# Regrouping the experts into nine units of mixed width, with two late units instead of three and a faster DMA estimate in the static plan

A Trainium2 kernel in Tile, reviewed for correctness before it was run.

## The reference

~~~python
import math
import jax, jax.numpy as jnp
from jax import lax
import numpy as np
D_MODEL = 1024
BATCH = 1
SEQ = 256
DEPTH = 1
PLE_DIM = 256
EPS = 1e-6
FOX_HEADS = 8
FOX_HEAD_DIM = 64
FOX_BLOCK = 128
FOX_WIDTH = FOX_HEADS * FOX_HEAD_DIM
GDN_HEADS = 4
GDN_HEAD_DIM = 128
GDN_CONV = 4
GDN_CHUNK = 64
GDN_WIDTH = GDN_HEADS * GDN_HEAD_DIM
N_GROUPS = 4
EXPERTS_PER_GROUP = 8
N_EXPERTS = N_GROUPS * EXPERTS_PER_GROUP
TOP_K_IN_GROUP = 2
EXPERT_FF = 256
IN_SPLITS = (FOX_WIDTH, FOX_WIDTH, FOX_WIDTH, FOX_HEADS, 3 * GDN_WIDTH, GDN_HEADS, GDN_HEADS, GDN_WIDTH, D_MODEL, D_MODEL)
IN_WIDTH = 3 * FOX_WIDTH + FOX_HEADS + 4 * GDN_WIDTH + 2 * GDN_HEADS + 2 * D_MODEL
kernel_name = 'hybrid_fox_gdn_hmoe_block'
def rmsnorm(x, g):
    xf = x.astype(jnp.float32)
    y = xf * lax.rsqrt(jnp.mean(xf * xf, axis=-1, keepdims=True) + EPS)
    return (y * g.astype(jnp.float32)).astype(x.dtype)
def l2norm(x):
    xf = x.astype(jnp.float32)
    return xf * lax.rsqrt(jnp.sum(xf * xf, axis=-1, keepdims=True) + EPS)
def _split_columns(z, sizes):
    parts, start = [], 0
    for n in sizes:
        parts.append(z[..., start:start + n])
        start += n
    return parts
def _heads(t, n):
    return t.reshape(t.shape[:-1] + (n, -1))
def forgetting_attention(q, k, v, f_logit, b_forget):
    log_f = jax.nn.log_sigmoid(f_logit.astype(jnp.float32) + b_forget.astype(jnp.float32))
    cum = jnp.transpose(jnp.cumsum(log_f, axis=1), (0, 2, 1))
    scale = FOX_HEAD_DIM ** -0.5
    seq = q.shape[1]
    outs = []
    for blk in range(seq // FOX_BLOCK):
        lo, hi = blk * FOX_BLOCK, (blk + 1) * FOX_BLOCK
        s = jnp.einsum('bqhd,bkhd->bhqk', q[:, lo:hi], k[:, :hi], preferred_element_type=jnp.float32) * scale
        s = s + cum[:, :, lo:hi, None] - cum[:, :, None, :hi]
        causal = jnp.arange(hi)[None, :] <= (lo + jnp.arange(FOX_BLOCK))[:, None]
        pr = jax.nn.softmax(jnp.where(causal, s, -jnp.inf), axis=-1)
        outs.append(jnp.einsum('bhqk,bkhd->bqhd', pr.astype(v.dtype), v[:, :hi]))
    return jnp.concatenate(outs, axis=1)
def causal_depthwise_conv(x, w):
    c = x.shape[-1]
    return lax.conv_general_dilated(x, w[:, None, :].astype(x.dtype), window_strides=(1,),
                                    padding=[(GDN_CONV - 1, 0)],
                                    dimension_numbers=('NWC', 'WIO', 'NWC'),
                                    feature_group_count=c)
def gated_delta_rule(q, k, v, g, beta):
    bsz, seq, nh, dk = q.shape
    dv = v.shape[-1]
    C = GDN_CHUNK
    n = seq // C
    def chunks(t):
        t = t.reshape((bsz, n, C, nh) + t.shape[3:])
        return jnp.moveaxis(t, (1, 3), (0, 2))
    qc, kc, vc = chunks(q), chunks(k), chunks(v)
    bc = chunks(beta)
    gc = jnp.cumsum(chunks(g), axis=-1)
    idx = jnp.arange(C)
    lower = idx[:, None] >= idx[None, :]
    strict = idx[:, None] > idx[None, :]
    decay = jnp.exp(jnp.where(lower, gc[..., :, None] - gc[..., None, :], -jnp.inf))
    kb = kc * bc[..., None]
    lmat = jnp.where(strict, jnp.einsum('nbhid,nbhjd->nbhij', kb, kc) * decay, 0.0)
    amat = lmat + jnp.eye(C, dtype=jnp.float32)
    rhs = jnp.concatenate([vc * bc[..., None], kb * jnp.exp(gc)[..., None]], axis=-1)
    sol = lax.linalg.triangular_solve(amat, rhs, left_side=True, lower=True, unit_diagonal=True)
    u, w = sol[..., :dv], sol[..., dv:]
    intra = jnp.einsum('nbhid,nbhjd->nbhij', qc, kc) * decay
    q_dec = qc * jnp.exp(gc)[..., None]
    k_dec = kc * jnp.exp(gc[..., -1:] - gc)[..., None]
    g_last = jnp.exp(gc[..., -1])
    def step(state, xs):
        q_i, k_i, u_i, w_i, a_i, g_i = xs
        v_new = u_i - jnp.einsum('bhcd,bhde->bhce', w_i, state)
        o = jnp.einsum('bhcd,bhde->bhce', q_i, state) + jnp.einsum('bhij,bhje->bhie', a_i, v_new)
        state = state * g_i[..., None, None] + jnp.einsum('bhcd,bhce->bhde', k_i, v_new)
        return state, o
    state0 = jnp.zeros((bsz, nh, dk, dv), jnp.float32)
    _, o = lax.scan(step, state0, (q_dec, k_dec, u, w, intra, g_last))
    return jnp.moveaxis(o, (0, 2), (1, 3)).reshape(bsz, seq, nh, dv)
def hybrid_mixer(h, w_in, b_forget, conv_w, a_log, dt_bias, g_onorm, w_o_fox, w_o_delta, w_out):
    f32 = jnp.float32
    z = h @ w_in
    fq, fk, fv, ff, qkv, da, db, dz, gate_fox, gate_delta = _split_columns(z, IN_SPLITS)
    y_fox = forgetting_attention(_heads(fq, FOX_HEADS), _heads(fk, FOX_HEADS), _heads(fv, FOX_HEADS), ff, b_forget)
    y_fox = y_fox.reshape(h.shape[:-1] + (FOX_WIDTH,)) @ w_o_fox
    qkv = jax.nn.silu(causal_depthwise_conv(qkv, conv_w)).astype(f32)
    dq, dk, dv = _split_columns(qkv, (GDN_WIDTH, GDN_WIDTH, GDN_WIDTH))
    q = l2norm(_heads(dq, GDN_HEADS)) * GDN_HEAD_DIM ** -0.5
    k = l2norm(_heads(dk, GDN_HEADS))
    v = _heads(dv, GDN_HEADS)
    beta = jax.nn.sigmoid(db.astype(f32))
    g = -jnp.exp(a_log.astype(f32)) * jax.nn.softplus(da.astype(f32) + dt_bias.astype(f32))
    o = gated_delta_rule(q, k, v, g, beta)
    o = rmsnorm(o, g_onorm) * jax.nn.silu(_heads(dz, GDN_HEADS).astype(f32))
    y_delta = o.reshape(h.shape[:-1] + (GDN_WIDTH,)).astype(h.dtype) @ w_o_delta
    merged = jax.nn.sigmoid(gate_fox) * y_fox + jax.nn.sigmoid(gate_delta) * y_delta
    return merged @ w_out
def hierarchical_moe(h, w_group, b_group, w_router, b_router, w_gate, w_up, w_down):
    f32 = jnp.float32
    bsz, seq, d = h.shape
    t = h.reshape(-1, d)
    gl = (t @ w_group).astype(f32) + b_group.astype(f32)
    pg = jax.nn.softmax(gl, axis=-1)
    g_sel = jnp.argmax(gl, axis=-1)
    p_sel = jnp.take_along_axis(pg, g_sel[:, None], axis=-1)
    el = ((t @ w_router).astype(f32) + b_router.astype(f32)).reshape(-1, N_GROUPS, EXPERTS_PER_GROUP)
    el = jnp.take_along_axis(el, g_sel[:, None, None], axis=1)[:, 0]
    pe = jax.nn.softmax(el, axis=-1)
    top_p, top_i = lax.top_k(pe, TOP_K_IN_GROUP)
    top_p = top_p / jnp.sum(top_p, axis=-1, keepdims=True)
    w_grp = jnp.sum(jax.nn.one_hot(top_i, EXPERTS_PER_GROUP, dtype=f32) * top_p[..., None], axis=1)
    gate = (jax.nn.one_hot(g_sel, N_GROUPS, dtype=f32)[:, :, None] * (p_sel * w_grp)[:, None, :]).reshape(-1, N_EXPERTS)
    gate = gate.astype(t.dtype)
    out = jnp.zeros_like(t)
    for e in range(N_EXPERTS):
        hid = jax.nn.silu(t @ w_gate[e]) * (t @ w_up[e])
        out = out + gate[:, e:e + 1] * (hid @ w_down[e])
    return out.reshape(bsz, seq, d)
def setup_inputs(seed: int = 0) -> dict:
    key = jax.random.key(seed)
    ks = jax.random.split(key, 24)
    f32 = jnp.float32
    L = DEPTH
    def nrm(k, shape, fan_in):
        return jax.random.normal(k, shape, f32) * fan_in ** -0.5
    def gain(k, shape):
        return 1.0 + 0.02 * jax.random.normal(k, shape, f32)
    dt = jnp.exp(jax.random.uniform(ks[7], (L, GDN_HEADS), f32, minval=math.log(1e-3), maxval=math.log(1e-1)))
    return {
        'x': jax.random.normal(ks[0], (BATCH, SEQ, D_MODEL), f32),
        'p': jax.random.normal(ks[1], (L, BATCH, SEQ, PLE_DIM), f32),
        'g_mix': gain(ks[2], (L, D_MODEL)),
        'w_in': nrm(ks[3], (L, D_MODEL, IN_WIDTH), D_MODEL),
        'b_forget': jax.random.uniform(ks[4], (L, FOX_HEADS), f32, minval=1.0, maxval=6.0),
        'conv_w': nrm(ks[5], (L, GDN_CONV, 3 * GDN_WIDTH), GDN_CONV),
        'a_log': jnp.log(jax.random.uniform(ks[6], (L, GDN_HEADS), f32, minval=1.0, maxval=16.0)),
        'dt_bias': dt + jnp.log(-jnp.expm1(-dt)),
        'g_onorm': gain(ks[8], (L, GDN_HEAD_DIM)),
        'w_o_fox': nrm(ks[9], (L, FOX_WIDTH, D_MODEL), FOX_WIDTH),
        'w_o_delta': nrm(ks[10], (L, GDN_WIDTH, D_MODEL), GDN_WIDTH),
        'w_out': nrm(ks[11], (L, D_MODEL, D_MODEL), D_MODEL),
        'g_ffn': gain(ks[12], (L, D_MODEL)),
        'w_group': nrm(ks[13], (L, D_MODEL, N_GROUPS), D_MODEL),
        'b_group': 0.01 * jax.random.normal(ks[14], (L, N_GROUPS), f32),
        'w_router': nrm(ks[15], (L, D_MODEL, N_EXPERTS), D_MODEL),
        'b_router': 0.01 * jax.random.normal(ks[16], (L, N_EXPERTS), f32),
        'w_gate': nrm(ks[17], (L, N_EXPERTS, D_MODEL, EXPERT_FF), D_MODEL),
        'w_up': nrm(ks[18], (L, N_EXPERTS, D_MODEL, EXPERT_FF), D_MODEL),
        'w_down': nrm(ks[19], (L, N_EXPERTS, EXPERT_FF, D_MODEL), EXPERT_FF),
        'g_ple': gain(ks[20], (L, D_MODEL)),
        'w_ple_gate': nrm(ks[21], (L, D_MODEL, D_MODEL), D_MODEL),
        'w_ple_proj': nrm(ks[22], (L, PLE_DIM, D_MODEL), PLE_DIM),
        'g_final': gain(ks[23], (D_MODEL,)),
    }
def reference(x, p, g_mix, w_in, b_forget, conv_w, a_log, dt_bias, g_onorm, w_o_fox, w_o_delta, w_out,
              g_ffn, w_group, b_group, w_router, b_router, w_gate, w_up, w_down,
              g_ple, w_ple_gate, w_ple_proj, g_final):
    for i in range(DEPTH):
        h = rmsnorm(x, g_mix[i])
        x = x + hybrid_mixer(h, w_in[i], b_forget[i], conv_w[i], a_log[i], dt_bias[i], g_onorm[i],
                             w_o_fox[i], w_o_delta[i], w_out[i])
        x = x + hierarchical_moe(rmsnorm(x, g_ffn[i]), w_group[i], b_group[i], w_router[i], b_router[i],
                                 w_gate[i], w_up[i], w_down[i])
        ple_gate = jax.nn.sigmoid(rmsnorm(x, g_ple[i]) @ w_ple_gate[i])
        x = x + ple_gate * (p[i] @ w_ple_proj[i])
    return rmsnorm(x, g_final)
_drawn_inputs = setup_inputs
def setup_inputs(seed=0):
    import zlib
    import numpy as np
    out = dict(_drawn_inputs(seed))
    spreads = {}
    factors = {'g_onorm': 4.485,
     'b_group': 15.056,
     'b_router': 3.624,
     'g_ple': 61.006,
     'g_final': 8.428,
     'g_ffn': 3.518}
    for name, (base, spread) in spreads.items():
        noise = np.random.default_rng([zlib.crc32(name.encode()), seed]).standard_normal(out[name].shape)
        drawn = base * np.exp(spread * noise) if base else spread * noise
        out[name] = __import__('jax').numpy.asarray(drawn.astype(out[name].dtype))
    for name, factor in factors.items():
        out[name] = (out[name] * factor).astype(out[name].dtype)
    return out
~~~

## The kernel before

This version passed the check below.

Parts that the change does not touch are left out, as marked.

~~~python
import concourse.bass as bass
import concourse.tile as tile
from concourse import mybir
import math
from contextlib import ExitStack
F32 = mybir.dt.float32
F32R = mybir.dt.float32r
BF = mybir.dt.bfloat16
I32 = mybir.dt.int32
AF = mybir.ActivationFunctionType
OP = mybir.AluOpType
AX = mybir.AxisListType
PSUM = bass.MemoryType.PSUM
EPS = 1e-6
BIG = 1e30
D = 1024
T = 256
E = 32
CAP = 64
NSTAY, NWIDE = 6, 8
UNITS = [list(range(e, e + 2)) for e in range(0, NWIDE, 2)] + [list(range(e, e + 4)) for e in range(NWIDE, E, 4)]
NU = len(UNITS)
WPG = (7, "g")
UE, UL = NU - 3, NU - 1
FEW = 16
FIRST = UNITS[UE - 1][0]
PIECES = [(0, 2), (2, 3), (3, 4)]
HALVES = [(0, 2), (2, 4)]
def pieces_of(u):
    return PIECES if u[-1] == E - 1 else HALVES
_KEEP = [("ident", 128), ("g_mix", 8), ("before", 128), ("g_ffn", 8), ("g_rt", 8), ("g_ple", 8),
         ("b_rt", 36), ("w_rt", 288), ("slots", CAP), ("first", E), ("lead", 4), ("base", 33), ("places", 34)]
_MIX = [("upper", 128), ("mD", 128), ("mDT", 128), ("lv", 160), ("conv", 48), ("g_on", 1),
        ("b12", 12), ("sg12", 12), ("a_log", 4), ("w_sm", 128)]
def _cols(spec):
    at, n = {}, 0
    for name, w in spec:
        at[name] = (n, n + w)
        n += w
    return at, n
KEEP, NKEEP = _cols(_KEEP)
MIX, NMIX = _cols(_MIX)
IN_TILES = [f"{n}{i}" for n, c in (("k", 2), ("fk", 2), ("fq", 2), ("fv", 2), ("v", 2), ("q", 2), ("gf", 4), ("dz", 2),
                                   ("gd", 4)) for i in range(c)]
IN_COL = {"k": 2056, "v": 2568, "q": 1544, "fk": 512, "fq": 0, "fv": 1024, "gf": 3600, "dz": 3088, "gd": 4624}
class Timed:
# ... lines 47 to 54 left out
    def cost(self, op, a):
# ... lines 56 to 58 left out
        if self.key == "P":
            if op == "transpose":
                return 0.11
            if a[2].dtype == F32:
                return 0.04 if n <= 36 else max(0.213, n / 600) if a[0].shape[0] == 128 else max(0.06, n / (1060 if a[0].shape[0] == 64 else 2000))
            return max(0.107, n / 2400)
        if self.key == "V" and n < 80:
            return 0.22
        fixed, each = {"S": (0.08, 0.00083), "V": (0.13, 0.00104), "G": (0.15, 0.0025)}[self.key]
        if op in ("tensor_scalar", "tensor_copy") and self.key == "V" and a[1].space != PSUM:
            each *= 0.6
        return fixed + n * each
class Plan:
    HOP = 0.15
    def __init__(self, nc):
        self.free = dict.fromkeys("PSVGD", 0.0)
        self.at = self.end = 0.0
        self.told, self.runs = {}, []
        self.scale, self.bias = {}, 0.0
        self.P, self.S, self.V, self.G = (Timed(self, k, e) for k, e in zip("PSVG", (nc.tensor, nc.scalar, nc.vector,
                                                                                      nc.gpsimd)))
    def spend(self, key, us):
        self.free[key] = max(self.free[key], self.at) + us
        self.end = max(self.end, self.free[key] + self.HOP)
    def load(self, since, nbytes):
        self.free["D"] = max(self.free["D"], since) + nbytes / 360e3
        return self.free["D"] + 2.0
    def tell(self, name, at=None):
        self.told.setdefault(name, []).append(self.end if at is None else at)
    def after(self, name, n=1):
        return lambda: 0.0 if n <= 0 else self.told[name][n - 1] if len(self.told.get(name, ())) >= n else None
    def add(self, gen, dense=False):
        r = [self.end, None, gen, dense]
        if dense:
            self.runs.append(r)
        else:
            self.runs.insert(sum(not q[3] for q in self.runs), r)
    def run(self):
        while self.runs:
            best = None
            for r in self.runs:
                t = r[1]() if r[1] else r[0]
                if t is None:
                    continue
                t = max(t, r[0], self.free["P"] if r[3] else 0.0)
                v = t + (self.bias if r[3] else 0.0)
                if best is None or v < best[2]:
                    best = t, r, v
            assert best, [r[2].__name__ for r in self.runs]
            t, r, _ = best
            self.at = self.end = t
            try:
                r[1] = next(r[2])
# ... lines 112 to 114 left out
class Ring:
    def __init__(self, nc, plan, queue):
        self.nc, self.plan, self.queue, self.free, self.here, self.cap = nc, plan, list(queue), [], {}, 0
        self.index, self.pieces, self.more = None, None, {}
    def add(self, pool, tag, first, last, kept=0):
        self.free += [(pool, f"{tag}{i}", self.plan.end) for i in range(first, last)]
        self.cap += last - first - kept
        self.pump()
    def take(self, dtype):
        pool, tag, at = self.free.pop(0)
        return pool.tile([128, 2048], dtype, name=tag), (pool, tag), at
    def give(self, slot):
        self.free.append(slot + (self.plan.end,))
        self.pump()
    def pump(self):
        while self.queue:
            name, src, k, j = self.queue[0]
            if k < 0 and self.index is None or not (j and j[0]) and not (self.free and len(self.here) < self.cap):
                return
            self.queue.pop(0)
            if j and j[0]:
                (t, slot, _), at = self.here[name], 0.0
            else:
                t, slot, at = self.take(F32)
            i = E + k
            if j is not None:
                a, b = (c * D // 2 for c in j)
                self.rows(t[:, a:b], src, self.pieces[j][:, i - FIRST:i - FIRST + 1])
                at = self.more[name, j] = self.plan.load(at, (b - a) * 512)
                if j[0]:
                    continue
            else:
                if k < 0:
                    self.rows(t, src, self.index[:, i:i + 1])
                elif k == 0:
                    for c in range(0, 2048, 1024):
                        self.nc.sync.dma_start(t[:, c:c + 1024], src[:, c:c + 1024])
                else:
                    (self.nc.gpsimd if name[:3] == "wpg" else self.nc.sync).dma_start(
                        t if k == 1 else t.rearrange("p (k c) -> p k c", k=k), src)
                at = self.plan.load(at, 1 << 20)
            self.here[name] = (t, slot, at)
    def rows(self, out, src, index):
        self.nc.gpsimd.indirect_dma_start(out=out, out_offset=None, in_=src,
# ... lines 159 to 161 left out
    def there(self, *names):
        return lambda: max(self.here[n][2] for n in names) if all(n in self.here for n in names) else None
    def arrived(self, j, *names):
        return lambda: max(self.more[n, j] for n in names) if all((n, j) in self.more for n in names) else None
    def done(self, name):
        self.give(self.here.pop(name)[1])
class Splitter:
# ... lines 169 to 210 left out
    def lower(self, name, j):
        self.ready[name, j][4] = self.plan.end
        if j:
            self.ring.done(name)
    def there(self, name, j, part=1):
        return lambda: self.ready[name, j][3 + part] if (name, j) in self.ready else None
    def get(self, name, j):
# ... lines 218 to 221 left out
def hybrid_block(tc, x, p_t, w_in, w_o_fox, w_o_delta, w_out, w_gate, w_up, w_down, w_ple_gate,
# ... lines 223 to 225 left out
    V, S, P, G = plan.V, plan.S, plan.P, plan.G
# ... lines 227 to 233 left out
    keep = outer.enter_context(tc.tile_pool(name="keep", bufs=1))
    ring_a = outer.enter_context(tc.tile_pool(name="ring_a", bufs=1))
    NA, NQ, NB, NC, NS = 8, 4, 5, 3, 3
# ... lines 237 to 277 left out
    mb = mixb.enter_context(tc.tile_pool(name="mb", bufs=1))
    xt = mb.tile([128, 2, D], F32, name="xt")
    kp = keep.tile([128, NKEEP], F32, name="kp")
# ... lines 281 to 284 left out
    ma = mixa.enter_context(tc.tile_pool(name="ma", bufs=1, side="right"))
    mx = ma.tile([128, NMIX], F32, name="mx")
# ... lines 287 to 297 left out
    ones = keep.tile([128, 128], F32, name="ones")
    G.memset(ones, 1.0)
    pps = ExitStack()
    psp = pps.enter_context(tc.tile_pool(name="psp", bufs=1, space=PSUM))
    BUFS = {"mm": 3, "fx": 2}
    count = {"mm": 0}
    tf = mb.tile([128, 8, T], F32, name="tf")
    td = mb.tile([128, 8, T], F32, name="td")
# ... lines 306 to 309 left out
    def ps_t(tag):
# ... lines 311 to 313 left out
        return psp.tile([128, 512], F32, name=tag, bufs=BUFS.get(tag, 1))
# ... lines 315 to 319 left out
    def rsqrt_steps(items, pool, times=1.0):
        f = -(times * 27 / 1024) ** (1 / 15)
        tmps = [pool.tile([128, y.shape[-1]], F32, name=f"rs_{tag}") for y, _, tag in items]
# ... lines 323 to 353 left out
    hH = ma.tile([128, 8, T], F32R, name="hH")
    hL = ma.tile([128, 8, T], F32R, name="hL")
    xs = td.rearrange("p (t a) c -> p t (a c)", t=2)
    st = keep.tile([128, 2, 4], F32, name="st_mix")
# ... lines 358 to 410 left out
    yf = mb.tile([128, 2048], F32R, name="yf")
    ws2 = yf[:, 0:256].rearrange("p (k c) -> p k c", k=8)
    smT = ma.tile([32, 256], F32, name="smT")
    sm, sm0 = (ma.tile([128, 2, 16], F32, name=n) for n in ("sm", "sm0"))
    a12, e12, u12, v12, l12 = (ma.tile([128, 2, 12], F32, name=n) for n in ("a12", "e12", "u12", "v12", "l12"))
    beta, bh, ng, gc, ed, bw = (ma.tile([128, 2, 4], F32, name=n) for n in ("beta", "bh", "ng", "gc", "ed", "bw"))
    gn = ma.tile([128, 8], F32, name="gn")
    al = ma.tile([128, 4], F32, name="al")
    lf = ma.tile([128, 2, 8], F32, name="lf")
    cumT = td[0:8, 0:2, :]
    slots = [ring_a.tile([128, 2048], F32, name=f"rq{i}") for i in range(NQ)]
    qa, ka = (a[0:66].rearrange("p (h t) -> p h t", h=8) for a in slots[:2])
    identb = ma.tile([128, 128], BF, name="identb")
    causal = ma.tile([128, 128], BF, name="causalb")
    ident32 = ma.tile([128, 1, 32], F32, name="ident32")
# ... lines 426 to 526 left out
    def conv_evac(dst, base):
        def f(c, ps):
            w = conv[:, base + c, :]
            a = ma.tile([128, T], F32, name="cva", bufs=2)
# ... lines 531 to 537 left out
            th = ma.tile([128, T], F32, name="cvt", bufs=2)
# ... lines 539 to 546 left out
    dzs = mb.tile([128, 4, T], F32, name="dzs")
    yfH = yf[:, 0:1024].rearrange("p (h t) -> p h t", h=4)
    yfL = yf[:, 1024:2048].rearrange("p (h t) -> p h t", h=4)
    oH = mb.tile([128, 4, T], F32R, name="oH")
    oL = mb.tile([128, 4, T], F32R, name="oL")
# ... lines 552 to 559 left out
    def fv_evac(c, ps):
        a = ma.tile([128, T], F32, name="cva", bufs=2)
# ... lines 562 to 579 left out
    def dz_evac(c, ps):
        th = ma.tile([128, T], F32, name="cvt", bufs=2)
# ... lines 582 to 588 left out
    def gdn(c):
        cs = slice(c * 128, (c + 1) * 128)
        nm = f"{c}"
        def big(n):
            return ma.tile([128, 4, 128], F32, name=n + nm)
# ... lines 594 to 610 left out
        ss = ma.tile([128, 8], F32, name="ss" + nm)
        l32, b32, x32, y32, z32 = (ma.tile([128, 4, 32], F32, name=f"{n}{nm}") for n in ("l3", "b3", "x3", "y3", "z3"))
# ... lines 613 to 738 left out
        if c == 0:
# ... lines 740 to 749 left out
            s1 = ma.tile([128, 4, 128], F32, name="s1")
# ... lines 751 to 805 left out
    def fox(h2):
# ... lines 807 to 817 left out
        def top(ps):
            m = ma.tile([128, 6], F32, name="fmx", bufs=2)
# ... lines 820 to 822 left out
        def expo(ps, m):
            p = ma.tile([128, 384], F32, name="fpr", bufs=2)
# ... lines 825 to 836 left out
        def back(ps):
            t = ma.tile([128, 384], F32, name="fpt", bufs=2)
# ... lines 839 to 924 left out
    mr = outer.enter_context(tc.tile_pool(name="mr", bufs=1, side="right"))
    xH = mr.tile([128, 2, 8, 128], F32R, name="xx0")
    xL = mr.tile([128, 2, 8, 128], F32R, name="xx1")
    ring.add(mr, "rb", 0, NB)
    g0 = mr.tile([128, 2, 2, 128], F32R, name="G0")
    pps = ExitStack()
    psp = pps.enter_context(tc.tile_pool(name="psp2", bufs=1, space=PSUM))
# ... lines 932 to 949 left out
    lg = keep.tile([128, 2, 36], F32, name="lg")
    st2 = keep.tile([128, 2, 4], F32, name="st2")
    wrt = K("w_rt").rearrange("p (k c) -> p k c", k=8)
    h2T = tf.rearrange("p h t -> p (h t)").rearrange("p (t k q) -> p t k q", t=2, k=8)
    def out_proj():
        for k, ts in [(k, (0, 1)) for k in range(5)] + [(k, (t,)) for t in range(2) for k in range(5, 8)]:
# ... lines 956 to 959 left out
            for t in ts:
                tt = slice(t * 128, (t + 1) * 128)
                for n in range(2):
                    for a, w in ((mH, hi), (mH, lo), (mL, hi)):
# ... lines 964 to 979 left out
    def residual(t):
        for n in range(2):
            yield after(f"acc{t}", n + 1)
            s = slice(n * 512, (n + 1) * 512)
            V.tensor_tensor(xt[:, t, s], xt[:, t, s], acc[t][n], op=OP.add)
            tell(f"x2{t}")
            plan.add(squares(t, n))
            yield
        xv = xt[:, t, :].rearrange("p (q k) -> p k q", k=8)
        for qs, on in ([slice(0, 64), G], [slice(64, 128), S]) if t else ([slice(0, 128), G],):
            if on is S:
                yield after("h2T", 4)
# ... lines 992 to 998 left out
    def squares(t, n):
        S.activation(td[:, 4 * t + 2 * n:4 * t + 2 * n + 2, :].rearrange("p k q -> p (k q)"), xt[:, t, n * 512:(n + 1) * 512],
                     AF.Square, scale=1.0 / 32, accum_out=st2[:, t, n:n + 1])
        tell(f"sq{t}")
        yield
    m8 = keep.tile([128, 2, 8], F32, name="m8")
    sc = keep.tile([128, 2, 8], F32, name="sc")
    g4 = keep.tile([128, 2, 4], F32, name="g4")
    el, tmp, sel, rk = (keep.tile([128, 2, E], F32, name=n) for n in ("el", "tmp", "sel", "rk"))
    gr = keep.tile([128, 2, E, 2], F32, name="gr")
    before, first = K("before"), K("first")
    def ffn_norm(t):
        yield after(f"sq{t}", 2)
        V.scalar_tensor_tensor(st2[:, t, 2:3], st2[:, t, 0:1], EPS, st2[:, t, 1:2], op0=OP.add, op1=OP.add)
        for i, _ in enumerate(rsqrt_steps([(st2[:, t, 3:4], st2[:, t, 2:3], f"ffn{t}")], keep)):
            if t and i == 1:
                places(0)
        tell(f"rstd{t}")
    def busy(n):
        for _ in range(n):
            P.matmul(pl[0][:, 128:256], ones, ones, start=True, stop=True)
    pl = [ps_t(tag) for tag in ("gate", "up")]
    def turned(t, n):
# ... lines 1022 to 1025 left out
        tell("h2T")
    def logits(t, n):
        for k in range(4 * n, 4 * n + 4):
            P.matmul(pl[t][:, 0:36], h2T[:, t, k, :], wrt[:, k, :], start=k == 0, stop=k == 7)
    def last_tile():
        for n in range(2):
            yield after("sq1", n + 1)
            turned(1, n)
            yield
        logits(1, 0)
        yield
        yield after("sel")
        rank(0)
        logits(1, 1)
        yield
        yield from ffn_norm(1)
        yield
        yield after("parts", 2)
        d = td[:, 0, :].rearrange("p (e s) -> p e s", s=CAP)
        for e in range(4):
            S.activation(d[:, e, :], K("slots"), AF.Square, scale=-1.0, bias=rk[:, 0, e:e + 1])
        S.activation(g0[:, 0].rearrange("p a (e s) -> p (a e) s", s=CAP), d, AF.Relu, scale=-1.0, bias=ones[:, 0:1])
        pr[1] = ps_t("mm")
        P.matmul(pr[1][:, 0:E], ones, sel[:, 0, :], start=True, stop=False)
        busy(6)
        for k in range(4):
            gather(0, k)
        yield from route(1)
        rank(1)
        for k in range(4, 8):
            gather(0, k)
        busy(0)
        places(1)
        yield
    xb = []
    def one_hot(g, ranks, us):
        m = g.shape[1] * 128 // len(us)
        places_ = late_slots if us[0] >= UNITS[UE][0] else K("slots")
        V.tensor_tensor(g.rearrange("p a (e s) -> p (a e) s", s=m),
                          places_[:, None, 0:m].to_broadcast([128, len(us), m]),
                          ranks[:, us[0]:us[-1] + 1, None].to_broadcast([128, len(us), m]), op=OP.is_equal)
    def gather(t, k):
        if t == 0 and k % 2 == 0:
            xb.append(ps_t(f"sum{k // 4}{k // 2 % 2}"))
        for part in (xH, xL):
            P.matmul(xb[k // 2][:, k % 2 * 256:k % 2 * 256 + 256], part[:, t, k, :], g0[:, t].rearrange("p a s -> p (a s)"),
                     start=t == 0 and k % 2 == 0 and part is xH,
                     stop=t == 1 and part is xL, skip_group_check=True)
    def route(t):
        yield after(f"rstd{t}")
        V.scalar_tensor_tensor(lg[:, t, :], pl[t][:, 0:36], st2[:, t, 3:4], K("b_rt"), op0=OP.mult, op1=OP.add)
        g, m, e = g4[:, t], sc[:, t], el[:, t]
        V.tensor_reduce(m[:, 0:1], lg[:, t, 0:4], axis=AX.X, op=OP.max)
        yield
        V.scalar_tensor_tensor(g, lg[:, t, 0:4], m[:, 0:1], K("lead"), op0=OP.is_ge, op1=OP.mult)
        V.tensor_reduce(m[:, 1:2], g, axis=AX.X, op=OP.max)
        yield
        V.scalar_tensor_tensor(e.rearrange("p (g e) -> p g e", g=4), g[:, :, None].to_broadcast([128, 4, 8]), m[:, 1:2],
                               lg[:, t, 4:36].rearrange("p (g e) -> p g e", g=4), op0=OP.subtract, op1=OP.add)
        yield
        V.max(m8[:, t], e)
        V.scalar_tensor_tensor(tmp[:, t], e, m8[:, t, 1:2], first, op0=OP.is_ge, op1=OP.mult)
        yield
        V.scalar_tensor_tensor(tmp[:, t], e, m8[:, t, 0:1], tmp[:, t], op0=OP.is_ge, op1=OP.add)
        V.max(m, tmp[:, t])
        V.tensor_scalar(sel[:, t], tmp[:, t], m[:, 1:2], None, op0=OP.is_ge)
        tell("sel")
    pr = [None, None]
    def rank(t):
        pr[t] = pr[t] or ps_t("mm")
        P.matmul(pr[t][:, 0:E], before, sel[:, t, :], start=t == 0, stop=True)
    def places(t):
        V.scalar_tensor_tensor(rk[:, t], pr[t][:, 0:E], 1.0, sel[:, t], op0=OP.add, op1=OP.mult)
        tell("rk")
    plan.add(spl.run(order2))
    plan.add(o_proj("wod", oH, oL, fuse_delta), dense=True)
# ... lines 1102 to 1112 left out
    mo = outer.enter_context(tc.tile_pool(name="mo", bufs=1))
    XT = mo.tile([128, 3, 8, 128], F32, name="XT")
    def half(i):
        return (i % 2) ^ (i // 2 % 3 == 1)
    ring.add(mo, "rc", 0, NC, -NS)
    count.update(ga=0)
    identr = mo.tile([128, 128], F32R, name="identr")
# ... lines 1120 to 1123 left out
    def add_x2():
        S.copy(identr, ident)
        G.memset(late_slots, -1.0)
        G.tensor_copy(late_slots[:, 0:FEW], K("slots")[:, 0:FEW])
        yield after("cb", 4 * 4)
        for t in range(2):
            for n in range(2):
                for part in (xH, xL):
                    P.matmul(total[t][n], identr, part[:, t, :, n * 64:(n + 1) * 64].rearrange("p k q -> p q k"),
                             start=False, stop=False)
                yield
        tell("x2in")
    def weights():
        yield after("X0", 8)
        V.tensor_scalar(sc[:, :, 0:1], m8[:, :, 0:1], -1.0, None, op0=OP.mult)
        V.tensor_reduce(sc[:, :, 1:2], lg[:, :, 0:4], axis=AX.X, op=OP.max, negate=True)
        yield
        for t in range(2):
            S.activation(tmp[:, t], el[:, t], AF.Exp, bias=sc[:, t, 0:1])
            S.activation(g4[:, t], lg[:, t, 0:4], AF.Exp, bias=sc[:, t, 1:2], accum_out=sc[:, t, 2:3])
        yield
        V.tensor_tensor(tmp, tmp, sel, op=OP.mult)
# ... lines 1146 to 1155 left out
    so = mo.tile([32, 36], F32, name="so")
    perm = mo.tile([32, E], F32, name="perm")
    rkp = K("before")[:, 0:2 * E].rearrange("p (t e) -> p t e", t=2)
    grp = mo.tile([128, 2, E, 2], F32, name="grp")
    rko = el
    big = keep.tile([128, 4], F32, name="ovf")
    flag = keep.tile([1, 1], I32, name="flag")
    idx = mo.tile([128, E], I32, name="idx")
    late = E - FIRST
    late_slots = K("before")[:, 2 * E:2 * E + 32]
    idp = {j: mo.tile([128, late], I32, name=f"idp{j[0]}{j[1]}") for j in dict.fromkeys(PIECES + HALVES)}
    rowf = mo.tile([128, late], F32, name="rowf")
    def order_experts():
        yield after("sel", 2)
        pt = ps_t("dn")
        for t in range(2):
            P.matmul(pt[0:32, 0:32], ones[:, 0:32], sel[:, t], start=t == 0, stop=t == 1)
        for t in range(2):
            P.matmul(pt[0:32, 32:33], sel[:, t], ones[:, 0:1], start=t == 0, stop=t == 1)
        yield
        keys, key, at = so[:, 0:32], so[:, 32:33], so[:, 33:34]
        V.scalar_tensor_tensor(key, pt[0:32, 32:33], 64.0, K("base")[0:32, 32:33], op0=OP.mult, op1=OP.add)
        V.scalar_tensor_tensor(keys, pt[0:32, 0:32], 64.0, K("base")[0:32, 0:32], op0=OP.mult, op1=OP.add)
        V.tensor_scalar(keys, keys, key, None, op0=OP.is_gt)
        V.tensor_reduce(at, keys, axis=AX.X, op=OP.add)
        V.tensor_scalar(perm, K("places")[0:32, 0:32], at, None, op0=OP.is_equal)
        yield
        pt = ps_t("dn")
        P.matmul(pt[:, 0:32], K("places")[0:32, 32:33].to_broadcast([32, 128]), perm, start=True, stop=True)
        yield
        V.tensor_scalar(idx, pt[:, 0:32], K("places")[:, 33:34], None, op0=OP.add)
        tell("idx")
        V.tensor_scalar(rowf, pt[:, E - late:E], K("places")[:, 33:34], None, op0=OP.add)
        ring.index, ring.pieces = idx, idp
        ring.pump()
        yield
        yield after("gate")
        yield from permute(rk, rkp, K("w_rt")[0:32, 0:256])
        tell("rkp")
        for (a, b), ix in idp.items():
            V.tensor_scalar(ix, rowf, 4.0 / (b - a), float(a // (b - a)), op0=OP.mult, op1=OP.add)
        yield after("weights")
        r = mo.tile([128, 2, 128], F32, name="hidT").rearrange("p k s -> p (k s)")[0:32]
        yield from permute(gr[:, :, :, 1], grp[:, :, :, 1], r)
        V.tensor_copy(grp[:, :, :, 0], gr[:, :, :, 0])
        tell("grp")
        V.tensor_scalar(so[:, 34:35], at, NWIDE - 0.5, 32.0, op0=OP.is_lt, op1=OP.mult)
        V.tensor_scalar(so[:, 35:36], at, UNITS[UE][0] - 0.5, float(FEW - 32), op0=OP.is_gt, op1=OP.mult)
        V.tensor_tensor(so[:, 34:35], so[:, 34:35], so[:, 35:36], op=OP.add)
        yield
        pt = ps_t("sum00")
        P.matmul(pt[:, 0:32], so[:, 34:35].to_broadcast([32, 128]), ident[0:32, 0:32], start=True, stop=True)
        yield
        for t in range(2):
            V.scalar_tensor_tensor(rko[:, t], rk[:, t], -32.0, pt[:, 0:32], op0=OP.add, op1=OP.subtract)
        V.tensor_reduce(big[:, 0:1], rko.rearrange("p t e -> p (t e)"), axis=AX.X, op=OP.max)
        yield
        pt = ps_t("sum00")
        P.transpose(pt[0:1, 0:128], big[:, 0:1], ident)
        yield
        V.tensor_reduce(big[0:1, 1:2], pt[0:1, 0:128], axis=AX.X, op=OP.max)
        V.tensor_scalar(flag, big[0:1, 1:2], 1.0, None, op0=OP.is_ge)
        tell("flag")
        yield
    def permute(src, dst, r):
        pt = ps_t("sum01")
        for t in range(2):
            P.transpose(pt[0:32, t * 128:(t + 1) * 128], src[:, t], ident)
        yield
        S.copy(r, pt[0:32, 0:256])
        yield
        for t in range(2):
            P.matmul(pt[:, 256 + t * 32:288 + t * 32], r[:, t * 128:(t + 1) * 128], perm, start=True, stop=True)
        yield
        V.tensor_copy(dst, pt[:, 256:320].rearrange("p (t e) -> p t e", t=2))
        yield
    QD, PR = {}, {}
    def group(i):
        yield after("rows", 2 * i - 2)
        yield after("group", i - 1)
        yield after("G", i)
        g = mo.tile([128, 2, 2, 128], F32R, name="G") if i % 2 else g0
        X = XT[:, (slice(0, 2), slice(0, 3, 2), slice(1, 3))[i % 3]]
        wt = mo.tile([128, 2, 2], F32, name="wt", bufs=2)
        QD[i] = (g, wt)
        if i:
            yield after("rkp")
        for t in range(2) if i else (1,):
            yield after("rk", t + 1)
            ranks = rkp if i else rk
            if half(2 * i) or 2 * i < UE <= 2 * i + 1:
                for a in range(2):
                    h = half(2 * i + a)
                    one_hot(g[:, t, h:h + 1], ranks[:, t], UNITS[2 * i + a])
            else:
                one_hot(g[:, t], ranks[:, t], UNITS[2 * i] + UNITS[2 * i + 1])
        tell("G")
        yield after("parts", 2)
        yield after("group", i)
        yield after("gu", max(0, 2 * i - 1))
        for k in range(8):
            if i:
                yield turn()
                pt = ps_t("ga")[:, 0:256]
                n = 0
                for t in range(2):
                    for part in (xH, xL):
                        P.matmul(pt, part[:, t, k, :], g[:, t].rearrange("p a s -> p (a s)"), start=n == 0, stop=n == 3)
                        n += 1
                plan.add(features_of(i, k, X, pt))
            else:
                gather(1, k)
                if k % 2:
                    for kk in (k - 1, k):
                        plan.add(features_of(i, kk, X, xb[kk // 2][:, kk % 2 * 256:kk % 2 * 256 + 256]))
                if k < 7:
                    continue
            yield
        yield after("grp" if i else "weights")
        yield turn()
        pt = ps_t("ga")
        for a in range(2):
            u = UNITS[2 * i + half(2 * i + a)]
            m = 128 // len(u)
            for t in range(2):
                for o, e in enumerate(u):
                    P.matmul(pt[o * m:(o + 1) * m, 2 * a:2 * a + 2], g[:, t, a, o * m:(o + 1) * m].bitcast(F32), (grp if i else gr)[:, t, e, :],
                             start=t == 0, stop=t == 1, skip_group_check=True)
        yield
        V.tensor_copy(wt.rearrange("p a b -> p (a b)"), pt[:, 0:4])
        tell("wt")
        tell("ga")
        tell("group")
        yield
    def features_of(i, k, X, pt):
        pt = pt.rearrange("p (a s) -> p a s", a=2)
        if True:
            S.activation(X[:, :, k], pt, AF.Copy, scale=K("g_ffn")[:, k:k + 1])
        else:
            V.tensor_scalar(X[:, :, k], pt, K("g_ffn")[:, k:k + 1], None, op0=OP.mult)
        tell(f"X{i}")
        if i:
            tell("ga")
        yield
    def gate_up():
        for i, u in enumerate(UNITS):
            m = 128 // len(u)
            X = XT[:, i % 3]
            yield after("th", i)
            pg = [None, None]
            for j, nm in enumerate("gu"):
                names = [f"{nm}{e}" for e in u]
                yield ring.there(*names)
                yield after("hd", i * j)
# ... lines 1310 to 1312 left out
                for k in range(8):
                    if k % 2 == 0:
                        yield after(f"X{i // 2}", k + 2)
                    for o in range(len(u)):
                        P.matmul(pg[j][o * m:(o + 1) * m], X[:, k, o * m:(o + 1) * m], w[o][:, k, :],
                                 start=k == 0, stop=k == 7, skip_group_check=True)
# ... lines 1319 to 1326 left out
    def silu(i, pg):
        yield after("wt", i // 2 + 1)
        wt = QD[i // 2][1]
        th = mo.tile([128, 256], F32, name="th")
        S.activation(th, pg, AF.Tanh, scale=wt[:, half(i), 0:1])
        yield
        V.scalar_tensor_tensor(th, th, 1.0, pg, op0=OP.add, op1=OP.mult)
# ... lines 1334 to 1336 left out
    def rows(i):
        yield after("G", i // 2 + 1)
        yield after("rows", i)
        yield after("cb", 4 * min(i - 1, UE))
        yield after("lp", 4 * (i - 1 - UE))
        yield after("gate", 1)
# ... lines 1343 to 1345 left out
        for t in range(2):
            P.transpose(pc[:, t * 128:(t + 1) * 128], g[:, t, half(i)], ident)
        yield
        c = mo.tile([128, T], F32R, name="C", bufs=2)
# ... lines 1350 to 1354 left out
    def rows2(i):
        yield after("crowd")
        yield after("rows", i + 1)
        yield after("wt", UE // 2 + 1)
        yield after("lp", 4 * max(0, i - UE - 1))
        yield lambda: None if using else 0.0
        using.append(i)
        g = K("w_rt")[:, 0:256].rearrange("p (t c) -> p t c", t=2)
        for t in range(2):
            V.tensor_tensor(g[:, t].rearrange("p (a o s) -> p a o s", a=2, o=4),
                            K("slots")[:, None, None, 0:FEW].to_broadcast([128, 2, 4, FEW]),
                            rkp[:, t, None, UNITS[i][0]:UNITS[i][-1] + 1, None].to_broadcast([128, 2, 4, FEW]), op=OP.is_equal)
        yield
        yield turn()
# ... lines 1369 to 1379 left out
    def hidden(i, pg):
# ... lines 1381 to 1399 left out
        hT = mo.tile([128, 2, 128], F32, name="hidT")
# ... lines 1401 to 1427 left out
    def parts(i, n, py):
# ... lines 1429 to 1433 left out
        yH, yL = (mo.tile([128, 512], F32R, name=a) for a in ("yH", "yL"))
# ... lines 1435 to 1446 left out
    def overflow():
        (flat, s1, _), (parts_, s2, _) = ring.take(F32), ring.take(F32R)
        def part(a, n):
            return flat[:, a:a + n]
        X = part(0, 512).rearrange("p (k s) -> p k s", k=8)
# ... lines 1452 to 1533 left out
    st = mo.tile([128, 2, 12], F32, name="stp")
# ... lines 1535 to 1584 left out
    def room():
        yield after("crowd")
        yield after("group", (NU + 1) // 2)
        features.append(mr.tile([128, 2, 8, 128], F32, name="xx0"))
# ... lines 1589 to 1651 left out
    def spread(i, j, src):
        yield after("cb", 4 * UE)
        yield after("lp", 4 * (i - UE) + j)
        yH, yL = (mo.tile([128, 512], F32R, name=a) for a in ("yH", "yL"))
# ... lines 1656 to 1736 left out
    def last_x3(j, yH, yL):
# ... lines 1738 to 1740 left out
        for t in range(2):
# ... lines 1742 to 1744 left out
            elif t == 0:
                yield after("ldn", len(PIECES) + j - 1)
                ps = ps_t("dn")
            pt = ps[:, t * n % 512:t * n % 512 + n]
            for part in (yH, yL):
                P.matmul(pt, PR[UL][:, t * 128:(t + 1) * 128], part, start=part is yH, stop=part is yL, skip_group_check=True)
            if n == 512:
                plan.add(last_add(j, xs[t], pt, t))
# ... lines 1753 to 1756 left out
    def last_add(j, x, ps, t):
# ... lines 1758 to 1761 left out
        for i in range(2) if t is None else (t,):
            S.activation(ple[1][:, 0:256 * (b - a)], x3(i)[:, 256 * a:256 * b], AF.Square, scale=1.0 / 32,
                         accum_out=st[:, i, j:j + 1])
            tell(f"sq3{j}")
# ... lines 1766 to 1778 left out
    def z_last():
        zs = [ps_t(tag) for tag in ("gate", "up")]
        for j, (a, b) in enumerate(PIECES):
            for n in range(2):
                yield after("hd", NU)
                yield after(f"ly{j}")
                for k in range(2 * a, 2 * b, 2):
                    product(zs[n], feat(UL - UE), k, n)
                if b == 4:
                    plan.add(last_z(n, zs[n]))
    def last_z(n, z):
# ... lines 1790 to 1793 left out
        yield
        yield after("C2", NU - UE)
        for t in range(2):
            for part in (zH, zL):
                P.matmul(PR["z", t, n], PR["C2", UL][:, t * 128:(t + 1) * 128], part, start=False, stop=part is zL)
            plan.add(finish(t, n, PR["z", t, n]))
            yield
    ths = XT.rearrange("p a k s -> p (a k s)")
    def finish(t, n, z):
        s = slice(n * 512, (n + 1) * 512)
        th = ths[:, (2 * t + n) * 512:(2 * t + n + 1) * 512]
        x = x3(t)[:, s]
# ... lines 1806 to 1816 left out
        yield
        S.activation(ple[1][:, 0:512], x, AF.Square, scale=1.0 / 32, accum_out=st[:, t, 5 + n:6 + n])
        tell(f"last{t}")
        if n == 0:
            V.tensor_tensor(th, x, ple[1][:, 1024:1536], op=OP.mult)
        yield
    def finals(t):
        yield after(f"last{t}", 2)
        V.scalar_tensor_tensor(st[:, t, 7:8], st[:, t, 5:6], EPS, st[:, t, 6:7], op0=OP.add, op1=OP.add)
        yield from rsqrt_steps([(st[:, t, 8:9], st[:, t, 7:8], f"f{t}")], mo)
        yield
        th, x, r = ths[:, 2 * t * 512:(2 * t + 1) * 512], x3(t)[:, 512:1024], st[:, t, 8:9]
        V.scalar_tensor_tensor(x, x, r, ple[1][:, 1536:2048], op0=OP.mult, op1=OP.mult)
        nc.sync.dma_start(out[t * 128:(t + 1) * 128, 512:1024], x)
        yield
        S.activation(th, th, AF.Copy, scale=r)
        nc.sync.dma_start(out[t * 128:(t + 1) * 128, 0:512], th)
        yield
    for i in range(NU // 2):
        plan.add(group(i))
    plan.add(add_x2())
    plan.add(order_experts())
    plan.add(weights())
    for i in range(NU):
        plan.add(rows(i))
    for i in range(UE, NU):
        plan.add(rows2(i))
    plan.add(crowded())
    plan.add(room())
    plan.add(scaled())
    plan.add(ple_rows())
    for t in range(2):
        plan.add(early_features(t))
    plan.add(gate_up(), dense=True)
    plan.add(norms())
    for t in range(2):
        plan.add(finals(t))
    plan.add(chain(z_early(), *[z_late(i) for i in range(UE, UL)], z_last()), dense=True)
    plan.HOP = 0.15
    plan.run()
    pps.close()
    outer.close()
def pack(inputs):
# ... lines 1860 to 1868 left out
    lv = [((i32 // s == j32 // s + 1) & (j32 // s % 2 == 0)).astype(f) for s in (1, 2, 4, 8, 16)]
    base = (np.maximum(NSTAY - np.arange(E), 0) * (1 << 15) + np.arange(63, 63 - E, -1)).astype(f)
    w_in = a["w_in"][0]
    w_sm = np.concatenate([w_in[:, 1536:1544], w_in[:, 3080:3088]], axis=1)
    w_rt = np.concatenate([a["w_group"][0], a["w_router"][0]], axis=1)
    keep = {
        "ident": (i == j).astype(f), "g_mix": kmajor(a["g_mix"][0]), "before": (j > i).astype(f),
        "g_ffn": a["g_ffn"][0].reshape(128, 8), "g_rt": kmajor(a["g_ffn"][0]), "g_ple": kmajor(a["g_ple"][0]),
        "b_rt": rep(np.concatenate([a["b_group"][0], a["b_router"][0]])),
        "w_rt": w_rt.reshape(8, 128, 36).transpose(1, 0, 2).reshape(128, 288), "slots": rep(np.arange(1, CAP + 1, dtype=f)),
        "first": rep((np.arange(64, 32, -1) / 64).astype(f)),
        "lead": rep((np.arange(4, 0, -1) * BIG).astype(f)),
# ... lines 1881 to 1883 left out
    mix = {
# ... lines 1885 to 1888 left out
        "b12": rep(np.concatenate([a["b_forget"][0], a["dt_bias"][0]])),
        "sg12": rep(np.concatenate([-np.ones(8, f), np.ones(4, f)])),
        "a_log": rep(a["a_log"][0]),
        "w_sm": w_sm.reshape(8, 128, 16).transpose(1, 0, 2).reshape(128, 128),
# ... lines 1893 to 1907 left out
def kernel(**inputs):
# ... lines 1909 to 1912 left out
    for name, a in arrays_of(inputs).items():
        arrays[f"in_{name}"] = a
        args.append(nc.dram_tensor(f"in_{name}", a.shape, mybir.dt.from_np(a.dtype), kind="ExternalInput").ap())
    out = nc.dram_tensor("out_0", (T, D), F32, kind="ExternalOutput").ap()
# ... lines 1917 to 1921 left out
~~~

## The change

The 32 places are regrouped from ten units to nine. Places 0-1 and 6-7 keep 64 slots each, while the staying places 2-5 now share one four-expert unit with 32 slots each. Only the last two units remain on the 16-row late path. The one-hot builders, the gather, the weight columns and the capacity test behind the overflow flag are adapted to units of different width and to a last group that holds one unit. The plan's DMA rate rises to 415 GB/s so that its static order follows the expected loads more closely.

~~~diff
--- before.py
+++ after.py
@@ -16,13 +16,13 @@
 D = 1024
 T = 256
 E = 32
 CAP = 64
-NSTAY, NWIDE = 6, 8
-UNITS = [list(range(e, e + 2)) for e in range(0, NWIDE, 2)] + [list(range(e, e + 4)) for e in range(NWIDE, E, 4)]
+NSTAY = 6
+UNITS = [[0, 1], [2, 3, 4, 5], [6, 7]] + [list(range(e, e + 4)) for e in range(8, E, 4)]
 NU = len(UNITS)
 WPG = (7, "g")
-UE, UL = NU - 3, NU - 1
+UE, UL = NU - 2, NU - 1
 FEW = 16
 FIRST = UNITS[UE - 1][0]
 PIECES = [(0, 2), (2, 3), (3, 4)]
 HALVES = [(0, 2), (2, 4)]
@@ -80,9 +80,9 @@
     def spend(self, key, us):
         self.free[key] = max(self.free[key], self.at) + us
         self.end = max(self.end, self.free[key] + self.HOP)
     def load(self, since, nbytes):
-        self.free["D"] = max(self.free["D"], since) + nbytes / 360e3
+        self.free["D"] = max(self.free["D"], since) + nbytes / 415e3
         return self.free["D"] + 2.0
     def tell(self, name, at=None):
         self.told.setdefault(name, []).append(self.end if at is None else at)
     def after(self, name, n=1):
@@ -1040,12 +1040,15 @@
         yield
         yield from ffn_norm(1)
         yield
         yield after("parts", 2)
-        d = td[:, 0, :].rearrange("p (e s) -> p e s", s=CAP)
-        for e in range(4):
-            S.activation(d[:, e, :], K("slots"), AF.Square, scale=-1.0, bias=rk[:, 0, e:e + 1])
-        S.activation(g0[:, 0].rearrange("p a (e s) -> p (a e) s", s=CAP), d, AF.Relu, scale=-1.0, bias=ones[:, 0:1])
+        d = td[:, 0, :]
+        for i in range(2):
+            m = 128 // len(UNITS[i])
+            for o, e in enumerate(UNITS[i]):
+                S.activation(d[:, 128 * i + o * m:128 * i + (o + 1) * m], K("slots")[:, 0:m], AF.Square, scale=-1.0,
+                             bias=rk[:, 0, e:e + 1])
+        S.activation(g0[:, 0].rearrange("p a s -> p (a s)"), d, AF.Relu, scale=-1.0, bias=ones[:, 0:1])
         pr[1] = ps_t("mm")
         P.matmul(pr[1][:, 0:E], ones, sel[:, 0, :], start=True, stop=False)
         busy(6)
         for k in range(4):
@@ -1198,9 +1201,14 @@
         r = mo.tile([128, 2, 128], F32, name="hidT").rearrange("p k s -> p (k s)")[0:32]
         yield from permute(gr[:, :, :, 1], grp[:, :, :, 1], r)
         V.tensor_copy(grp[:, :, :, 0], gr[:, :, :, 0])
         tell("grp")
-        V.tensor_scalar(so[:, 34:35], at, NWIDE - 0.5, 32.0, op0=OP.is_lt, op1=OP.mult)
+        x = so[:, 0:1]
+        V.tensor_scalar(x, at, -3.5, None, op0=OP.add)
+        V.tensor_tensor(x, x, x, op=OP.mult)
+        V.tensor_scalar(x, x, 4.0, None, op0=OP.is_gt)
+        V.tensor_scalar(so[:, 34:35], at, 7.5, 32.0, op0=OP.is_lt, op1=OP.mult)
+        V.tensor_tensor(so[:, 34:35], so[:, 34:35], x, op=OP.mult)
         V.tensor_scalar(so[:, 35:36], at, UNITS[UE][0] - 0.5, float(FEW - 32), op0=OP.is_gt, op1=OP.mult)
         V.tensor_tensor(so[:, 34:35], so[:, 34:35], so[:, 35:36], op=OP.add)
         yield
         pt = ps_t("sum00")
@@ -1230,8 +1238,10 @@
         V.tensor_copy(dst, pt[:, 256:320].rearrange("p (t e) -> p t e", t=2))
         yield
     QD, PR = {}, {}
     def group(i):
+        us = range(2 * i, min(2 * i + 2, NU))
+        hs = slice(half(2 * i), half(2 * i) + 1) if len(us) == 1 else slice(0, 2)
         yield after("rows", 2 * i - 2)
         yield after("group", i - 1)
         yield after("G", i)
         g = mo.tile([128, 2, 2, 128], F32R, name="G") if i % 2 else g0
@@ -1242,14 +1252,17 @@
             yield after("rkp")
         for t in range(2) if i else (1,):
             yield after("rk", t + 1)
             ranks = rkp if i else rk
-            if half(2 * i) or 2 * i < UE <= 2 * i + 1:
-                for a in range(2):
-                    h = half(2 * i + a)
-                    one_hot(g[:, t, h:h + 1], ranks[:, t], UNITS[2 * i + a])
+            if i in (1, 3) or half(2 * i) or len(us) == 1:
+                for u in us:
+                    h = half(u)
+                    one_hot(g[:, t, h:h + 1], ranks[:, t], UNITS[u])
+            elif i:
+                one_hot(g[:, t], ranks[:, t], UNITS[2 * i] + UNITS[2 * i + 1])
             else:
-                one_hot(g[:, t], ranks[:, t], UNITS[2 * i] + UNITS[2 * i + 1])
+                for u in us:
+                    one_hot(g[:, t, u:u + 1], ranks[:, t], UNITS[u])
         tell("G")
         yield after("parts", 2)
         yield after("group", i)
         yield after("gu", max(0, 2 * i - 1))
@@ -1259,11 +1272,12 @@
                 pt = ps_t("ga")[:, 0:256]
                 n = 0
                 for t in range(2):
                     for part in (xH, xL):
-                        P.matmul(pt, part[:, t, k, :], g[:, t].rearrange("p a s -> p (a s)"), start=n == 0, stop=n == 3)
+                        P.matmul(pt[:, 0:128 * len(us)], part[:, t, k, :], g[:, t, hs].rearrange("p a s -> p (a s)"),
+                                 start=n == 0, stop=n == 3)
                         n += 1
-                plan.add(features_of(i, k, X, pt))
+                plan.add(features_of(i, k, X[:, hs], pt[:, 0:128 * len(us)]))
             else:
                 gather(1, k)
                 if k % 2:
                     for kk in (k - 1, k):
@@ -1273,23 +1287,23 @@
             yield
         yield after("grp" if i else "weights")
         yield turn()
         pt = ps_t("ga")
-        for a in range(2):
-            u = UNITS[2 * i + half(2 * i + a)]
+        for a in range(2)[hs]:
+            u = UNITS[2 * i + (half(2 * i + a) if len(us) > 1 else 0)]
             m = 128 // len(u)
             for t in range(2):
                 for o, e in enumerate(u):
                     P.matmul(pt[o * m:(o + 1) * m, 2 * a:2 * a + 2], g[:, t, a, o * m:(o + 1) * m].bitcast(F32), (grp if i else gr)[:, t, e, :],
                              start=t == 0, stop=t == 1, skip_group_check=True)
         yield
-        V.tensor_copy(wt.rearrange("p a b -> p (a b)"), pt[:, 0:4])
+        V.tensor_copy(wt[:, hs].rearrange("p a b -> p (a b)"), pt[:, 2 * hs.start:2 * hs.stop])
         tell("wt")
         tell("ga")
         tell("group")
         yield
     def features_of(i, k, X, pt):
-        pt = pt.rearrange("p (a s) -> p a s", a=2)
+        pt = pt.rearrange("p (a s) -> p a s", s=128)
         if True:
             S.activation(X[:, :, k], pt, AF.Copy, scale=K("g_ffn")[:, k:k + 1])
         else:
             V.tensor_scalar(X[:, :, k], pt, K("g_ffn")[:, k:k + 1], None, op0=OP.mult)
@@ -1831,9 +1845,9 @@
         yield
         S.activation(th, th, AF.Copy, scale=r)
         nc.sync.dma_start(out[t * 128:(t + 1) * 128, 0:512], th)
         yield
-    for i in range(NU // 2):
+    for i in range((NU + 1) // 2):
         plan.add(group(i))
     plan.add(add_x2())
     plan.add(order_experts())
     plan.add(weights())
~~~

## The check

The check is the build for the chip, then a run in the instruction-level simulator with its race detector on. The run must end, and the outputs must be finite and agree with the reference within bounds. The ways it can end:

A. it passes
B. a data race: two accesses to the same memory (SBUF, PSUM or DRAM) that nothing orders, a PSUM bank conflict among them
C. a semaphore race: a wait that different increments can meet, or an increment or clear that is not ordered with a wait and can change what the wait sees
D. deadlock or hang: instructions wait on each other for ever, whether the build finds the cycle, the simulator stops, or the run times out
E. NaN or inf turns up in an output or on the way
F. wrong values: finite, but they differ from the reference by more than the check allows
G. a read of memory that was never written or still holds another tile's data, or an access out of bounds
H. the build refuses the kernel: no space, an operand or instruction that the hardware rules do not allow, or a check of the builder such as low-precision accumulation
I. the chip stops the program with an error

## The review, before the run

**New constants.** `UNITS` is [0,1], [2..5], [6,7], [8..11] … [28..31]. `NU` goes from 10 to 9, `UL` from 9 to 8, and `UE` stays 7. `FIRST` becomes 20 and `late` 12. `idp` and `rowf` shrink, so they need no more SBUF.

**The single-unit group (i=4, unit 8).**
- `half(8)` is 0 ^ (4 % 3 == 1) = 1, so `hs = slice(1, 2)`.
- `one_hot` fills `g[:, t, 1:2]`. The gather reads `g[:, t, hs]` into `pt[:, 0:128]`.
- `X` is `XT[:, 0:3:2]`, so `X[:, hs]` is XT index 2. `gate_up` reads `XT[:, 8 % 3]`, which is also index 2.
- The `wt` loop runs `range(2)[slice(1, 2)]`, giving a=1 and columns 2:4. The copy moves `pt[:, 2:4]` to `wt[:, 1]`, and `silu` reads `wt[:, half(8), 0:1]`.
- `rows(8)` transposes `g[:, t, half(i)]`, which is half 1. In the visible code neither the unwritten half of `wt` nor the stale half of `g0` is read.

**Mixed-width groups.**
- Group 0 builds t=0 on ScalarE. Unit 0 covers columns 0-127 with m=64, and unit 1 covers 128-255 with m=32. Relu(1-d²) gives the one-hot, and the t=1 half uses separate `one_hot` calls of the same widths.
- Group 1 has `half(2)=1`: unit 2 goes to half 1 with m=64, unit 3 to half 0 with m=32. The weight loop swaps the same way.
- Group 2 stays joint, with 8 experts and m=32.
- Group 3 is split, so unit 6 (first place 20 < 24) uses `slots` and unit 7 uses `late_slots`.

**PSUM written bits.** In the `wt` matmuls each half finishes both `t` passes before the next half's `start`. A later clear of the bank's bits for those quadrants (the skill's PSUM page) therefore interrupts no open sum. Mixing m=64 with m=32 does not change that, and output partitions stay 32-aligned.

**Capacity and overflow flag.** (at-3.5)² > 4 is false at 2..5 (at most 2.25) and true at 1 and 6 (6.25). With `at < 7.5`, the extra 32 goes to places 0, 1, 6 and 7 only. Places from 24 up get -16, which matches `late_slots`. The scratch `x = so[:, 0:1]` lies over `keys`, whose last read is the reduction into `at`. It is local to `order_experts`, so the kernel input `x` is not disturbed. A count above 32 at experts 2-5 raises the flag as for other narrow places. `NSTAY = 6` matches units 0 and 1, so group 0 may use unpermuted `rk` and `gr`.

**Counts against waits.**
- Five groups run, `(NU + 1) // 2`. That meets `after("group", 5)` in `room`, `wt` 5 and `G` 5 for unit 8, and eight `X4`.
- `cb` still reaches 4·7=28. `rows(8)` waits for 28, so unit 6's `C` slot is released before reuse. Its `lp` wait is 0.
- `C2` waits for NU-UE=2, and two `rows2` run.
- `turn` and `ga` are unchanged at nine per later group.

**Ring.** Unit 1 needs four g tiles and then four u tiles together, as later units already did. The staying experts need 18 tiles and the four batches hold 20 slots. `i - FIRST` stays non-negative if piecewise loads begin at unit `UE - 1`, as the definition of `FIRST` implies.

**Order.** The DMA rate changes only Python's static order. Data dependencies and slot reuse are still tracked by Tile, and the order in which slots are reused in the plan is guarded by conditions such as `after(...)`. A different order could expose a missing guard, but none was found in the visible generators.

**Numerics.** Unit 6 moves to the ordinary 32-slot path with the same arithmetic. A gather 128 columns wide in F32R changes cost only.

**Least trusted.** The unshown late path (`z_late`, `feat`, `crowded`, `overflow`) and the queue construction deserve the least trust. A leftover `NWIDE` would stop the build or the plan, and a literal tied to ten units could. Visible code there uses `UE`, `UL` and `NU`, and `UE` keeps its value.

A 72, B 2, C 1, D 7, E 2, F 7, G 3, H 5, I 1.

Forecast: A.

## The result

The version passed the check. It also gave the right result on a Trainium2 chip.

## Which parts matter

Each of these was run through the same check:

- the change without its part at lines 20 to 24 (from `NSTAY, NWIDE = 6, 8`) of the kernel before: passed the check
- the change without its part at lines 84 to 1047 (from `self.free["D"] = max(self.free["D"], since) + nbytes / 360e3`) of the kernel before: gave wrong values ("output 0 (1, 256, 1024): relative error 2.195e-01 (under 2e-2 is asked for); farthest at (0, 97, 237): -21.661338806152344 for 23.303010940551758")
- the change without its part at lines 1246 to 1265 (from `if half(2 * i) or 2 * i < UE <= 2 * i + 1:`) of the kernel before: was refused by the build ("ValueError: Cannot solve for e in group ["e", "s"]. input_dims = [["p"], ["a"], ["e", "s"]], input_shape = [128, 2, 128], assignments = {"s": 42} /   line 1866, in hybrid_block: plan.run() /   line 111, in run: r[1] = next(r[2])")

## Why

**Two layouts for one unit.** Unit 1 now holds places 2 to 5 in one block of 128 columns, 32 slots each. Its one-hot rows come from two builders. Tile 0 is built on ScalarE inside `last_tile`, and tile 1 is built by `one_hot` in `group(0)`. The two must agree column by column, because the gather sums both tiles into the same columns.

The new ScalarE loop takes `m = 128 // len(UNITS[i])` and writes `d[:, 128 * i + o * m:128 * i + (o + 1) * m]`. That gives columns 128, 160, 192 and 224 for experts 2 to 5, as `one_hot` does for `UNITS[1]` alone.

A run shows what this carries. With lines 84 to 1047 as before, the output is wrong by 2.195e-01. The old loop gives 64 columns each to experts 0 to 3. Columns 160 to 191 then hold expert 2's slots 33 to 64, and 192 to 223 hold expert 3's first slots. The weight loop reads those columns as experts 3 and 4. The farthest element is row 97, a token of tile 0, which fits. That run also restored the 360e3 rate, so it does not separate the two edits. The layout clash alone explains it by reading.

**The joint one-hot.** `one_hot` computes `m = g.shape[1] * 128 // len(us)`, which holds only if both units have one width. Units 0 and 1 together have 6 experts, and 256 // 6 is 42. The run without lines 1246 to 1265 stops with `assignments = {"s": 42}`. Group 0 is the only mixed group that the old condition sends to the joint call. `half(2)` is 1 for group 1, and `2 * i < UE <= 2 * i + 1` already splits group 3. The new literal `i in (1, 3)` replaces that test, so its 3 is tied to `UE` being 7.

**The last group.** Group 4 has only unit 8, and `half(8)` is 1, so `hs` is `slice(1, 2)`.
- The gather, `X[:, hs]`, the `wt` copy and the reader `wt[:, half(i), 0:1]` all use half 1.
- `XT[:, 0:3:2]` at half 1 is index 2, and `gate_up` reads `XT[:, 8 % 3]`, also 2.
- Copying `pt[:, 0:4]` as before would take in columns 0 and 1, which this trip's weight matmuls never write (not run).

**The flag.** (at-3.5)² is at most 2.25 for places 2 to 5 and at least 6.25 for the other places below 8. The extra 32 therefore goes to 0, 1, 6 and 7. Keeping the old test would hide a count of 33 to 64 in places 2 to 5 (not run).

**The constants.** With lines 20 to 24 as before, the rest still passes on ten units. The rewritten builders therefore serve both tables, and the 415e3 rate with ten units does not break the check. With ten units every group is full, so that run never takes the single-unit branch. The whole version does, and so does the run without lines 84 to 1047, which gave wrong values.

**Not settled.** No run shows whether the flag was ever raised, so the overflow path and the new test may be untried by data. The late path is partly left out above. What the new rate does to speed is not shown.

## On a chip

This version also gave the right result on a Trainium2 chip, so that question is answered for the inputs that were run. Open is whether 415e3 fits the real loads: the code uses it only in the plan that fixes instruction order, and the Trainium skill's DMA page gives about 358 GB/s per core with both cores of an HBM pair streaming and 425 GB/s measured for one core at 16 MB. No timing is shown.

## The review in hindsight

The forecast was right. The deciding step was the walk over the groups with numbers: "Unit 0 covers columns 0-127 with m=64, and unit 1 covers 128-255 with m=32", set against "separate `one_hot` calls of the same widths" for t=1. These are the two places where the part-out runs broke, one with wrong values and one at the build. The trace of unit 8 through `hs`, `XT` and `wt` closed the branch that only the nine-unit table reaches.

One step is weaker than it sounds. "The staying experts need 18 tiles and the four batches hold 20 slots" compares totals only. `pump` admits a load that needs a slot by `self.free and len(self.here) < self.cap`, and `ring.add(mo, "rc", 0, NC, -NS)` changes `cap` by more than the slots it adds. The totals do not show that the ring cannot stall. The pass settles that, not the count. The review also accepted `i in (1, 3)` without saying that the 3 stands for `UE` being 7.

## What to carry to other kernels

When a table of tile shapes changes, find every builder of the same layout, including a copy written for another engine, and compare the column ranges for each row of the table. A helper that divides a total width by a count is only right for equal parts, so work out its quotient for each mixed call. When a last group becomes half full, follow one slice through producer, copy and reader. A change run against the old table tests the shared code but not the branches that only the new table reaches.
